# Scripted start-up schedule, split staging of the first weight block, and single-chunk tiles for the whole last group in a chunked matmul-and-scan kernel

A Trainium2 kernel in Tile, reviewed for correctness before it was run.

## The reference

~~~python
import numpy as np
def setup_inputs():
    B, S, D = (16, 2048, 1024)
    return {'x': np.random.randn(B, S, D).astype(np.float32), 'w': np.random.randn(D, D).astype(np.float32), 'decay': (0.9 * np.random.rand(D) + 0.05).astype(np.float32)}
def reference(x, w, decay):
    B, S, D = x.shape
    xw = x @ w
    out = np.zeros_like(xw)
    out[:, 0, :] = xw[:, 0, :].copy()
    for t in range(1, S):
        out[:, t, :] = decay[None, :] * out[:, t - 1, :] + xw[:, t, :]
    return out.astype(np.float32)
import numpy as _np_drawn
_drawn = setup_inputs
def setup_inputs():
    _np_drawn.random.seed(47498954)
    return _drawn()
~~~

## The kernel before

This version passed the check below.

~~~python
import dataclasses
from contextlib import ExitStack
import concourse.bass as bass
import concourse.tile as tile
from concourse import mybir
from concourse._compat import with_exitstack
from concourse.masks import make_identity
FP32 = mybir.dt.float32
BF16 = mybir.dt.bfloat16
ALU = mybir.AluOpType
def _ap(ap_obj: bass.AP, new_ap, extra_offset=0):
    return dataclasses.replace(
        ap_obj,
        ap=[list(p) for p in new_ap],
        offset=ap_obj.offset + extra_offset,
    )
@with_exitstack
def kernel_body(
    ctx: ExitStack,
    tc: tile.TileContext,
    x: bass.AP,
    w: bass.AP,
    decay: bass.AP,
    out: bass.AP,
):
    nc = tc.nc
    pin = tc.keep_in_program_order
    B, S, D = x.shape
    assert w.shape == (D, D)
    NQ = 4
    P = 32
    CQ = D // NQ
    K = CQ // P
    M = K // 2
    TL = 512
    NJ = TL // P
    NC = S // TL
    R = K // 2
    CH = D // 2
    CR = CH // NQ
    const = ctx.enter_context(tc.tile_pool(name="const", bufs=1))
    sb = ctx.enter_context(tc.tile_pool(name="sb", bufs=1))
    psp = ctx.enter_context(tc.tile_pool(name="psp", bufs=1, space=bass.MemoryType.PSUM))
    turns = {}
    def ring(pool, name, count, shape, dtype=FP32):
        i = turns[name] = turns.get(name, -1) + 1
        return pool.tile(shape, dtype, name=f"{name}{i % count}")
    def quad(q):
        return slice(q * P, (q + 1) * P)
    chunks = [(b, c * TL) for b in range(B) for c in range(NC)]
    nch = len(chunks)
    groups = [[c, c + 1] for c in range(0, nch, 2)]
    for g in groups:
        assert chunks[g[0]][0] == chunks[g[1]][0]
    dec = const.tile([128, K], FP32, name="dec")
    dec2 = psp.tile([128, 512], FP32, name="dec2")
    wsb = const.tile([128, K, K, NQ, P], BF16, name="wsb")
    wcols = wsb.rearrange("p k (h r) q i -> p k h q r i", h=2)
    def ot_tile(nj):
        return ring(sb, "ot", 4, [128, nj, CR])
    xb_of = {}
    xw_of = {}
    xt_of = {}
    def load(c, q, j0=0, j1=NJ):
        b, t0 = chunks[c]
        if c not in xb_of:
            xb_of[c] = ring(sb, "xb", 3, [128, NJ, CQ], BF16)
        pin(nc.gpsimd.dma_start(
            out=xb_of[c][quad(q), j0:j1],
            in_=_ap(x, [[D, P], [P * D, j1 - j0], [1, CQ]],
                    (b * S + t0 + j0 * P) * D + q * CQ)))
    def turn(c, j0=0, j1=NJ):
        if c not in xw_of:
            xw_of[c] = ring(sb, "xw", 2, [128, M, NJ, P, 2], BF16)
        src = xb_of[c][:, j0:j1].rearrange("p j c -> p (j c)").bitcast(FP32)
        dst = xw_of[c].rearrange("p m j i e -> p (m j i e)").bitcast(FP32)
        pin(nc.vector.transpose(
            out=dst.rearrange("p (m j i) -> p j m i", m=M, i=P)[:, j0:j1],
            in_=src.rearrange("p (j m c) -> p j m c", m=M, c=P)))
    def part(c, copy, m0, m1, j0=0, j1=NJ):
        if c not in xt_of:
            xt_of[c] = ring(sb, "xt", 5, [128, M, 2, TL], BF16)
        src = xw_of[c][:, m0:m1, j0:j1].rearrange("p m j i e -> p m e (j i)")
        pin(copy(out=xt_of[c][:, m0:m1, :, j0 * P:j1 * P], in_=src))
    def matmul(ps, n, k, xt, t0=0, t1=TL, start=0):
        pin(nc.tensor.matmul(
            out=ps[:, t0:t1],
            lhsT=wsb[:, k, n].rearrange("p q i -> p (q i)"),
            rhs=xt[:, k // 2, k % 2, t0:t1],
            start=(k == 0 and t0 == start),
            stop=(k == K - 1),
        ))
    last = {}
    class Tile:
        def __init__(self, g, n, ps, ot):
            self.b, self.t0 = chunks[g[0]]
            self.T = TL * len(g)
            self.n, self.ps, self.ot = n, ps, ot
            self.final = g == [nch - 1]
            if len(g) == 2:
                self.paired = n % R != R - 1
            else:
                self.paired = n % 2 == 0 and not (self.final and n == K - 2)
            self.so = ring(sb, "so", 4, [128, 2 * TL + 2])
            self.prev = None if self.t0 == 0 else last[n]
            if self.t0 + self.T < S:
                last[n] = const.tile([128, 1], FP32, name=f"keep{n}", bufs=2)
                self.keep = last[n]
            else:
                self.keep = None
        def decayed(self, src):
            h = ring(sb, "h", 4, [128, TL])[:, 0:self.T // 2]
            pin(nc.scalar.activation(
                out=h, in_=src, func=mybir.ActivationFunctionType.Copy,
                scale=dec[:, self.n:self.n + 1]))
            return h
        def pair(self):
            if not self.paired:
                return
            T = self.T
            self.xs = ring(sb, "xs", 3, [128, 2 * TL])[:, 0:T]
            pin(nc.scalar.copy(out=self.xs, in_=self.ps))
            g = self.decayed(self.ps[:, 0:T:2])
            if self.prev is None:
                pin(nc.gpsimd.memset(self.so[:, 1:2], 0.0))
            else:
                pin(nc.scalar.copy(out=self.so[:, 1:2], in_=self.prev))
            pin(nc.gpsimd.tensor_tensor(
                out=self.xs[:, 1:T:2], in0=g, in1=self.xs[:, 1:T:2], op=ALU.add))
        def scan(self):
            T, n, so = self.T, self.n, self.so
            if self.paired:
                pin(nc.vector.tensor_tensor_scan(
                    out=so[:, 3:T + 2:2],
                    data0=dec2[:, n:n + 1].to_broadcast([128, T // 2]),
                    data1=self.xs[:, 1:T:2],
                    initial=0.0 if self.prev is None else self.prev,
                    op0=ALU.mult,
                    op1=ALU.add,
                ))
            else:
                parts = self.ps if isinstance(self.ps, tuple) else (self.ps,)
                size = T // len(parts)
                before = 0.0 if self.prev is None else self.prev
                for i, ps in enumerate(parts):
                    t = 2 + i * size
                    pin(nc.vector.tensor_tensor_scan(
                        out=so[:, t:t + size],
                        data0=dec[:, n:n + 1].to_broadcast([128, size]),
                        data1=ps,
                        initial=before,
                        op0=ALU.mult,
                        op1=ALU.add,
                    ))
                    before = so[:, t + size - 1:t + size]
        def complete(self):
            T, so = self.T, self.so
            if self.paired:
                h = self.decayed(so[:, 1:T + 1:2])
                pin(nc.gpsimd.tensor_tensor(
                    out=so[:, 2:T + 2:2], in0=h, in1=self.xs[:, 0:T:2], op=ALU.add))
            if self.keep is not None:
                pin(nc.scalar.copy(out=self.keep, in_=so[:, T + 1:T + 2]))
        def back(self):
            T, n = self.T, self.n
            pin(nc.vector.transpose(
                out=self.ot[:, :, n % R * P:(n % R + 1) * P],
                in_=self.so[:, 2:T + 2].rearrange("p (i t) -> p i t", t=P)))
            if self.final:
                if n % 2:
                    self.store(n - 1, n + 1)
            elif n % R == R - 1:
                self.store(n + 1 - R, n + 1)
        def store(self, n0, n1):
            c0 = n0 % R * P
            size = (n1 - n0) * P
            for q in (0, 2, 1, 3):
                pin(nc.sync.dma_start(
                    out=_ap(out, [[D, P], [P * D, self.T // P], [1, size]],
                            (self.b * S + self.t0) * D + n0 // R * CH + q * CR + c0),
                    in_=self.ot[quad(q), :, c0:c0 + size]))
    room = [ot_tile(2 * NJ).rearrange("p j c -> p (j c)") for _ in range(2)]
    size = M * CH
    stage = {(0, 0): room[0][:, 0:size],
             (0, 1): room[0][:, size:size * 3 // 2].bitcast(BF16),
             (1, 0): room[1][:, 0:size // 2].bitcast(BF16),
             (1, 1): room[1][:, size // 2:size].bitcast(BF16)}
    def load_w(queue, h, e):
        for q in range(NQ):
            pin(queue.dma_start(
                out=stage[h, e][quad(q)].rearrange("p (m d) -> p m d", m=M),
                in_=_ap(w, [[2 * D, P], [2 * P * D, M], [1, CH]],
                        (q * CQ + e) * D + h * CH)))
    def settle(h, e, m, copy):
        src = stage[h, e][:, m * CH:(m + 1) * CH]
        pin(copy(out=wcols[:, 2 * m + e, h],
                 in_=src.rearrange("p (q r i) -> p q r i", q=NQ, r=R)))
    idle = const.tile([128, TL], BF16, name="idle")
    spare = ring(psp, "spare", 1, [128, TL])
    rows = const.tile([128, 2, P], FP32, name="rows")
    pin(nc.vector.memset(idle, 0.0))
    pin(nc.vector.memset(rows, 0.0))
    for _ in range(34):
        pin(nc.tensor.matmul(out=spare, lhsT=idle[:, 0:128], rhs=idle, start=True, stop=True))
    H = NJ // 2
    halves = ((0, H), (H, NJ))
    load_w(nc.sync, 0, 0)
    for q in range(NQ):
        pin(nc.sync.dma_start(
            out=rows[q * P:q * P + R],
            in_=_ap(decay, [[P, R], [CH, 2], [1, P]], q * CR)))
    for j0, j1 in halves:
        for q in range(NQ):
            load(0, q, j0, j1)
    load_w(nc.gpsimd, 0, 1)
    for j0, j1 in halves:
        for q in range(NQ):
            load(1, q, j0, j1)
    load_w(nc.gpsimd, 1, 0)
    load_w(nc.gpsimd, 1, 1)
    for q in range(NQ):
        load(2, q)
    def enter(c, j0, j1):
        turn(c, j0, j1)
        part(c, nc.vector.tensor_copy, 0, 2, j0, j1)
        part(c, nc.scalar.copy, 2, M, j0, j1)
    for e in range(2):
        for m in range(M):
            settle(0, e, m, nc.vector.tensor_copy if m < M // 2 else nc.scalar.copy)
        if e == 0:
            for j0, j1 in halves:
                enter(0, j0, j1)
    cols = const.tile([128, 2, P], FP32, name="cols")
    pin(nc.vector.transpose(out=cols, in_=rows))
    pin(nc.vector.tensor_copy(
        out=dec.rearrange("p (h r) -> p h r", h=2), in_=cols[:, :, 0:R]))
    pin(nc.vector.tensor_tensor(out=dec2[:, 0:K], in0=dec, in1=dec, op=ALU.mult))
    for j0, j1 in halves:
        enter(1, j0, j1)
    for m in range(M):
        settle(1, 0, m, nc.vector.tensor_copy)
    agenda = {}
    loads = []
    def at(step, f, *args):
        agenda.setdefault(step, []).append(lambda: f(*args))
    def turn_and_load(c):
        turn(c)
        if 2 <= c < nch - 3:
            loads.extend((c + 3, q) for q in range(NQ))
    for m in range(M):
        at(0, settle, 1, 1, m, nc.vector.tensor_copy)
    steps = {2: (3, 3, 4), 3: (4, 5, 5), 4: (7, 8, 10)}
    for gi, g in enumerate(groups):
        for l, c in enumerate(g):
            if c > 1:
                ahead = (-7, -6, -4) if l else (-11, -10, -8)
                when = steps.get(c, [gi * K + s for s in ahead])
                at(when[0], turn_and_load, c)
                at(when[1], part, c, nc.scalar.copy, 0, 2)
                at(when[2], part, c, nc.scalar.copy, 2, M)
    waiting = []
    def behind(new):
        if new is not None:
            new.pair()
        before = waiting[-1] if waiting else None
        if before is not None and before.paired:
            before.scan()
        if new is not None and not new.paired:
            new.scan()
        if before is not None:
            before.complete()
        waiting.append(new)
        if len(waiting) == 4:
            waiting.pop(0)
        for tl, lag in ((waiting[0] if len(waiting) == 3 else None, True),
                        (before, False)):
            if tl is not None and tl.paired == lag:
                tl.back()
    loads.extend((c, q) for c in (3, 4) for q in range(NQ))
    slots = [(g, n) for g in groups[:-1] for n in range(K)]
    slots += [(groups[-1], n) for n in range(R)]
    slots += [([c], n) for c in groups[-1] for n in range(R, K)]
    for step, (g, n) in enumerate(slots):
        T = TL * len(g)
        if n % R == 0:
            ot = ot_tile(NJ * len(g))
        if step == 0:
            heads = [ring(psp, "ps", 3, [128, T]) for _ in range(3)]
            firsts = [ps[:, 0:TL] for ps in heads] + [spare]
            for j0, j1 in halves:
                for k in range(0, K, 2):
                    for i in range(R):
                        matmul(firsts[i], i, k, xt_of[0], j0 * P, j1 * P)
            for k in range(1, K, 2):
                for i in range(R):
                    matmul(firsts[i], i, k, xt_of[0])
            for j0, j1 in halves:
                for i in range(2):
                    for k in range(K):
                        matmul(heads[i][:, TL:T], i, k, xt_of[1], j0 * P, j1 * P, j0 * P)
        if step < R:
            if n < 3:
                ps, second = heads[n], heads[n][:, TL:T]
            else:
                second = ring(psp, "ps", 3, [128, TL])
                ps = (spare, second)
            if n >= 2:
                for k in range(K):
                    matmul(second, n, k, xt_of[1])
        else:
            if len(g) == 2 or n % R < 3:
                ps = ring(psp, "ps", 3, [128, T])
            else:
                ps = ring(psp, "spare", 1, [128, TL])
            for k in range(K):
                for l, c in enumerate(g):
                    matmul(ps[:, l * TL:(l + 1) * TL], n, k, xt_of[c])
        behind(Tile(g, n, ps, ot))
        for f in agenda.pop(step, []):
            f()
        for _ in range(2 if len(loads) > NQ else 1):
            if loads:
                load(*loads.pop(0))
    behind(None)
    behind(None)
    assert not agenda and not loads
_INS = ['x', 'w', 'decay']
_OUTS = [((16, 2048, 1024), 'float32')]
def kernel(**inputs):
    import numpy as _np
    import concourse.bacc as _bacc
    import concourse.tile as _tile
    from concourse import mybir as _mybir
    from concourse.bass_utils import run_bass_kernel_spmd as _run
    nc = _bacc.Bacc("TRN2", target_bir_lowering=False, num_devices=1)
    arrays, args = {}, []
    for name in _INS:
        a = _np.ascontiguousarray(inputs[name])
        if a.dtype.kind in "iu":
            a = a.astype(_np.int64)
        arrays[f"in_{name}_dram"] = a
        args.append(nc.dram_tensor(f"in_{name}_dram", a.shape, _mybir.dt.from_np(a.dtype), kind="ExternalInput").ap())
    for i, (shape, dtype) in enumerate(_OUTS):
        dt = _mybir.dt.from_np(_np.dtype(dtype))
        args.append(nc.dram_tensor(f"out_{i}_dram", shape, dt, kind="ExternalOutput").ap())
    with _tile.TileContext(nc) as tc:
        kernel_body(tc, *args)
    r = _run(nc, [arrays], core_ids=[0])
    got = tuple(r.results[0][f"out_{i}_dram"] for i in range(len(_OUTS)))
    return got[0]
~~~

## The change

The change shortens the two ends of the pipeline. At the start, the first weight block is loaded in two pieces so that the first settle and `enter(0, ...)` can begin sooner. The first nine steps follow a hand-written `agenda` of deeds (pair, scan, complete, back, turn, part, settle, load), and later steps are generated by `usual`. At the end, the last group runs entirely as single chunks, and the paired form of the scan is used there for every tile except the last of each four and the second-last tile of the final chunk.

~~~diff
--- before.py
+++ after.py
@@ -96,12 +96,9 @@
             self.b, self.t0 = chunks[g[0]]
             self.T = TL * len(g)
             self.n, self.ps, self.ot = n, ps, ot
             self.final = g == [nch - 1]
-            if len(g) == 2:
-                self.paired = n % R != R - 1
-            else:
-                self.paired = n % 2 == 0 and not (self.final and n == K - 2)
+            self.paired = n % R != R - 1 and not (self.final and n == K - 2)
             self.so = ring(sb, "so", 4, [128, 2 * TL + 2])
             self.prev = None if self.t0 == 0 else last[n]
             if self.t0 + self.T < S:
                 last[n] = const.tile([128, 1], FP32, name=f"keep{n}", bufs=2)
@@ -180,20 +177,22 @@
                             (self.b * S + self.t0) * D + n0 // R * CH + q * CR + c0),
                     in_=self.ot[quad(q), :, c0:c0 + size]))
     room = [ot_tile(2 * NJ).rearrange("p j c -> p (j c)") for _ in range(2)]
     size = M * CH
-    stage = {(0, 0): room[0][:, 0:size],
-             (0, 1): room[0][:, size:size * 3 // 2].bitcast(BF16),
-             (1, 0): room[1][:, 0:size // 2].bitcast(BF16),
-             (1, 1): room[1][:, size // 2:size].bitcast(BF16)}
-    def load_w(queue, h, e):
+    stage = {(0, 0, 0): room[0][:, 0:size // 2],
+             (0, 0, M // 2): room[0][:, size // 2:size * 3 // 4].bitcast(BF16),
+             (0, 1, 0): room[0][:, size:size * 3 // 2].bitcast(BF16),
+             (1, 0, 0): room[1][:, 0:size // 2].bitcast(BF16),
+             (1, 1, 0): room[1][:, size // 2:size].bitcast(BF16)}
+    def load_w(queue, h, e, m0=0, m1=M):
         for q in range(NQ):
             pin(queue.dma_start(
-                out=stage[h, e][quad(q)].rearrange("p (m d) -> p m d", m=M),
-                in_=_ap(w, [[2 * D, P], [2 * P * D, M], [1, CH]],
-                        (q * CQ + e) * D + h * CH)))
+                out=stage[h, e, m0][quad(q)].rearrange("p (m d) -> p m d", m=m1 - m0),
+                in_=_ap(w, [[2 * D, P], [2 * P * D, m1 - m0], [1, CH]],
+                        (q * CQ + m0 * 2 * P + e) * D + h * CH)))
     def settle(h, e, m, copy):
-        src = stage[h, e][:, m * CH:(m + 1) * CH]
+        m0 = M // 2 if (h, e) == (0, 0) and m >= M // 2 else 0
+        src = stage[h, e, m0][:, (m - m0) * CH:(m - m0 + 1) * CH]
         pin(copy(out=wcols[:, 2 * m + e, h],
                  in_=src.rearrange("p (q r i) -> p q r i", q=NQ, r=R)))
     idle = const.tile([128, TL], BF16, name="idle")
     spare = ring(psp, "spare", 1, [128, TL])
@@ -203,16 +202,17 @@
     for _ in range(34):
         pin(nc.tensor.matmul(out=spare, lhsT=idle[:, 0:128], rhs=idle, start=True, stop=True))
     H = NJ // 2
     halves = ((0, H), (H, NJ))
-    load_w(nc.sync, 0, 0)
+    load_w(nc.sync, 0, 0, 0, M // 2)
     for q in range(NQ):
         pin(nc.sync.dma_start(
             out=rows[q * P:q * P + R],
             in_=_ap(decay, [[P, R], [CH, 2], [1, P]], q * CR)))
     for j0, j1 in halves:
         for q in range(NQ):
             load(0, q, j0, j1)
+    load_w(nc.gpsimd, 0, 0, M // 2, M)
     load_w(nc.gpsimd, 0, 1)
     for j0, j1 in halves:
         for q in range(NQ):
             load(1, q, j0, j1)
@@ -223,14 +223,15 @@
     def enter(c, j0, j1):
         turn(c, j0, j1)
         part(c, nc.vector.tensor_copy, 0, 2, j0, j1)
         part(c, nc.scalar.copy, 2, M, j0, j1)
+    for m in range(2):
+        settle(0, 0, m, (nc.vector.tensor_copy, nc.scalar.copy)[m])
+    for j0, j1 in halves:
+        enter(0, j0, j1)
     for e in range(2):
-        for m in range(M):
-            settle(0, e, m, nc.vector.tensor_copy if m < M // 2 else nc.scalar.copy)
-        if e == 0:
-            for j0, j1 in halves:
-                enter(0, j0, j1)
+        for m in range(0 if e else 2, M):
+            settle(0, e, m, (nc.vector.tensor_copy, nc.scalar.copy)[m % 2])
     cols = const.tile([128, 2, P], FP32, name="cols")
     pin(nc.vector.transpose(out=cols, in_=rows))
     pin(nc.vector.tensor_copy(
         out=dec.rearrange("p (h r) -> p h r", h=2), in_=cols[:, :, 0:R]))
@@ -238,49 +239,58 @@
     for j0, j1 in halves:
         enter(1, j0, j1)
     for m in range(M):
         settle(1, 0, m, nc.vector.tensor_copy)
-    agenda = {}
-    loads = []
-    def at(step, f, *args):
-        agenda.setdefault(step, []).append(lambda: f(*args))
+    slots = [(g, n) for g in groups[:-1] for n in range(K)]
+    slots += [([c], n) for c in groups[-1] for n in range(K)]
+    tiles = []
     def turn_and_load(c):
         turn(c)
         if 2 <= c < nch - 3:
             loads.extend((c + 3, q) for q in range(NQ))
-    for m in range(M):
-        at(0, settle, 1, 1, m, nc.vector.tensor_copy)
-    steps = {2: (3, 3, 4), 3: (4, 5, 5), 4: (7, 8, 10)}
-    for gi, g in enumerate(groups):
-        for l, c in enumerate(g):
-            if c > 1:
-                ahead = (-7, -6, -4) if l else (-11, -10, -8)
-                when = steps.get(c, [gi * K + s for s in ahead])
-                at(when[0], turn_and_load, c)
-                at(when[1], part, c, nc.scalar.copy, 0, 2)
-                at(when[2], part, c, nc.scalar.copy, 2, M)
-    waiting = []
-    def behind(new):
-        if new is not None:
-            new.pair()
-        before = waiting[-1] if waiting else None
-        if before is not None and before.paired:
-            before.scan()
-        if new is not None and not new.paired:
-            new.scan()
-        if before is not None:
-            before.complete()
-        waiting.append(new)
-        if len(waiting) == 4:
-            waiting.pop(0)
-        for tl, lag in ((waiting[0] if len(waiting) == 3 else None, True),
-                        (before, False)):
-            if tl is not None and tl.paired == lag:
-                tl.back()
-    loads.extend((c, q) for c in (3, 4) for q in range(NQ))
-    slots = [(g, n) for g in groups[:-1] for n in range(K)]
-    slots += [(groups[-1], n) for n in range(R)]
-    slots += [([c], n) for c in groups[-1] for n in range(R, K)]
+    loads = [(c, q) for c in (3, 4) for q in range(NQ)]
+    deeds = {
+        "P": lambda s: tiles[s].pair(),
+        "S": lambda s: tiles[s].scan(),
+        "C": lambda s: tiles[s].complete(),
+        "B": lambda s: tiles[s].back(),
+        "T": turn_and_load,
+        "X": lambda c: part(c, nc.scalar.copy, 0, 2),
+        "Y": lambda c: part(c, nc.scalar.copy, 2, M),
+        "W": lambda m: settle(1, 1, m, nc.vector.tensor_copy),
+        "L": lambda i: load(*loads.pop(0)) if loads else None,
+    }
+    agenda = {
+        0: "P0 W0 W1 W2 W3 L L",
+        1: "P1 S0 L L",
+        2: "P2 S1 C0 L L",
+        3: "S2 S3 C1 C2 B0 B1 B3 L L",
+        4: "P4 C3 T2 X2 Y2 B2 L",
+        5: "P5 S4 C4 T3 X3 L",
+        6: "P6 S5 C5 Y3 B4 L",
+        7: "S6 S7 C6 B5 L",
+        8: "P8 C7 T4 X4 B6 B7 L",
+    }
+    later = {}
+    for c in range(4, nch):
+        first = c // 2 * K
+        ahead = (7, 6, 4) if c % 2 else (11, 10, 8)
+        for letter, a in zip("TXY", ahead):
+            if c > 4 or letter == "Y":
+                later.setdefault(first - a, []).append(f"{letter}{c}")
+    def usual(s):
+        paired = [t.paired for t in tiles]
+        do = [f"P{s}"] if paired[s] else []
+        if paired[s - 1]:
+            do.append(f"S{s - 1}")
+        if not paired[s]:
+            do.append(f"S{s}")
+        do.append(f"C{s - 1}")
+        if paired[s - 2]:
+            do.append(f"B{s - 2}")
+        if not paired[s - 1]:
+            do.append(f"B{s - 1}")
+        return do + later.get(s, []) + ["L"] * (2 if len(loads) > NQ else 1)
     for step, (g, n) in enumerate(slots):
         T = TL * len(g)
         if n % R == 0:
             ot = ot_tile(NJ * len(g))
@@ -314,17 +324,15 @@
                 ps = ring(psp, "spare", 1, [128, TL])
             for k in range(K):
                 for l, c in enumerate(g):
                     matmul(ps[:, l * TL:(l + 1) * TL], n, k, xt_of[c])
-        behind(Tile(g, n, ps, ot))
-        for f in agenda.pop(step, []):
-            f()
-        for _ in range(2 if len(loads) > NQ else 1):
-            if loads:
-                load(*loads.pop(0))
-    behind(None)
-    behind(None)
-    assert not agenda and not loads
+        tiles.append(Tile(g, n, ps, ot))
+        for deed in agenda[step].split() if step in agenda else usual(step):
+            deeds[deed[0]](int(deed[1:] or 0))
+    end = len(slots)
+    for deed in f"C{end - 1} B{end - 1}".split():
+        deeds[deed[0]](int(deed[1:]))
+    assert not loads
 _INS = ['x', 'w', 'decay']
 _OUTS = [((16, 2048, 1024), 'float32')]
 def kernel(**inputs):
     import numpy as _np
~~~

## The check

The check is the build for the chip, then a run in the instruction-level simulator with its race detector on. The run must end, and the outputs must be finite and agree with the reference within bounds. The ways it can end:

A. it passes
B. a data race: two accesses to the same memory (SBUF, PSUM or DRAM) that nothing orders, a PSUM bank conflict among them
C. a semaphore race: a wait that different increments can meet, or an increment or clear that is not ordered with a wait and can change what the wait sees
D. deadlock or hang: instructions wait on each other for ever, whether the build finds the cycle, the simulator stops, or the run times out
E. NaN or inf turns up in an output or on the way
F. wrong values: finite, but they differ from the reference by more than the check allows
G. a read of memory that was never written or still holds another tile's data, or an access out of bounds
H. the build refuses the kernel: no space, an operand or instruction that the hardware rules do not allow, or a check of the builder such as low-precision accumulation
I. the chip stops the program with an error

## The review, before the run

**Output tile `ot` of steps 0–3 (least trusted place).** All four tiles share the `ot` made at step 0. `back` of tile n transposes into columns `n % R * P` onward. For n = 3 it also runs `self.store(n + 1 - R, n + 1)`, which reads `ot[quad(q), :, 0:128]`.

- The agenda gives `3: "S2 S3 C1 C2 B0 B1 B3 L L"` and `4: "P4 C3 T2 X2 Y2 B2 L"`, so B3 comes before B2.
- When the store is issued, columns 0:64 and 96:128 are written and columns 64:96 are not. B2's transpose is traced afterwards, so it only becomes a write that waits for the store. Nothing makes the store wait for B2.
- No later store covers this block. `out[0, 0:1024, q*128+64 : q*128+96]` therefore receives whatever the slot held.
- The ring has used ot0 and ot1 for `room`, so this tile is ot2. Its bytes are fresh and filled with NaN, and no earlier tile owned them.
- The old `behind` issued the lagging paired tile's back before the unpaired one. `usual` keeps that order, and so does `8: "... B6 B7 L"`. Only step 3 breaks it.

**Chunk 4's transposed input.** For c = 4, `first` = 16 and `ahead` = (11, 10, 8). Only Y passes `if c > 4 or letter == "Y"`, so `later[8] = ["Y4"]`.

- Step 8 is a key of `agenda`, and `agenda[step].split() if step in agenda else usual(step)` never consults `later[8]`. The string for step 8 has T4 and X4 but no Y4.
- `xt_of[4][:, 2:4]` is thus never written. The matmuls with k = 4..7 at steps 16–23 read it, also from a fresh slot (xt4).
- The old `assert not agenda` would have caught a lost entry. The new `assert not loads` does not.

Both places are ordered accesses to bytes nobody has written, so neither is a race.

**Rings, checked in trace order.**
- `so` (4): P4 needs B0 (step 3), P5 needs B1 (3), P6 needs B2 (4), S7 needs B3 and C3 (3, 4), P8 needs B4 (6). Safe.
- `xs` (3, paired tiles only): P4 needs C0 (2), P5 C1 (3), P6 C2 (3), P8 C4 (5). Safe.
- `h` (4): each is consumed inside its own deed. Safe.
- `ps` (3) and `spare`: each is read by P or S of its own step. Step 3's `second` reuses tile 0's slot, which P0 read at step 0. Safe.
- PSUM holds 3×2 + 1 + 1 = 8 banks, which the Trainium skill's PSUM page gives as the total. It fits.
- `xw` (2): T4 (8) follows Y2 (4), T5 (9) follows Y3 (6). Safe.
- `xt` (5): X5 (10) follows chunk 0's last matmul (7). Safe.
- `xb` (3): the load of c + 3 is queued by T(c). The first eight loads drain in steps 0–3, chunk 5 is complete at step 7 before T5 at 9, and chunk 6 is complete at step 10 before T6 at 13. The queue is empty near step 233, so the assert holds.

These orders leave no slot cycle.

**Weight staging.** (0,0,0) holds 1024 fp32 for m = 0, 1. (0,0,2) holds 512 fp32 words as 1024 bf16 for m = 2, 3. The pieces of `room[0]` are disjoint. The row offset `q * CQ + m0 * 2 * P + e` is right. The bf16 piece is loaded from `nc.gpsimd`; the skill's DMA page ties casting to that path. `W0..W3` at step 0 precede the first use at step 4.

**Tail.** There are 264 slots. Chunk 62 keeps its state for chunk 63 through `keep{n}`. In the final chunk B(n−1) precedes B(n) for each two-tile store, and the last tile is closed by `C{end-1} B{end-1}`. Safe.

**Numerics.** The paired recurrence is unchanged. Using it on more single chunks should not move the error much.

The first faulty act is the step-3 store reading never-written SBUF. If that is reported only through the NaN it carries, the result would be named E.

Chances: A 2%, B 1%, C 1%, D 2%, E 32%, F 3%, G 57%, H 1%, I 1%.

Forecast: G

## The result

The version read memory that it had not written, or went out of bounds.

~~~text
RuntimeError: Attempt to read data for sbuf tensor ot2_187 (id: 20) accessed memory that's partially uninitialized
~~~

## The repair

A later version passed the same check. Against the failing version:

~~~diff
--- before.py
+++ after.py
@@ -92,10 +92,10 @@
         ))
     last = {}
     class Tile:
-        def __init__(self, g, n, ps, ot):
+        def __init__(self, g, n, ps, ot, there):
             self.b, self.t0 = chunks[g[0]]
             self.T = TL * len(g)
-            self.n, self.ps, self.ot = n, ps, ot
+            self.n, self.ps, self.ot, self.there = n, ps, ot, there
             self.final = g == [nch - 1]
             self.paired = n % R != R - 1 and not (self.final and n == K - 2)
             self.so = ring(sb, "so", 4, [128, 2 * TL + 2])
@@ -163,11 +163,11 @@
             pin(nc.vector.transpose(
                 out=self.ot[:, :, n % R * P:(n % R + 1) * P],
                 in_=self.so[:, 2:T + 2].rearrange("p (i t) -> p i t", t=P)))
-            if self.final:
-                if n % 2:
-                    self.store(n - 1, n + 1)
-            elif n % R == R - 1:
-                self.store(n + 1 - R, n + 1)
+            self.there.add(n)
+            size = 2 if self.final else R
+            n0 = n // size * size
+            if self.there.issuperset(range(n0, n0 + size)):
+                self.store(n0, n0 + size)
         def store(self, n0, n1):
             c0 = n0 % R * P
             size = (n1 - n0) * P
@@ -270,13 +270,12 @@
         7: "S6 S7 C6 B5 L",
         8: "P8 C7 T4 X4 B6 B7 L",
     }
-    later = {}
-    for c in range(4, nch):
+    later = {10: ["Y4"]}
+    for c in range(5, nch):
         first = c // 2 * K
         ahead = (7, 6, 4) if c % 2 else (11, 10, 8)
         for letter, a in zip("TXY", ahead):
-            if c > 4 or letter == "Y":
-                later.setdefault(first - a, []).append(f"{letter}{c}")
+            later.setdefault(first - a, []).append(f"{letter}{c}")
     def usual(s):
         paired = [t.paired for t in tiles]
         do = [f"P{s}"] if paired[s] else []
@@ -293,7 +292,7 @@
     for step, (g, n) in enumerate(slots):
         T = TL * len(g)
         if n % R == 0:
-            ot = ot_tile(NJ * len(g))
+            ot, there = ot_tile(NJ * len(g)), set()
         if step == 0:
             heads = [ring(psp, "ps", 3, [128, T]) for _ in range(3)]
             firsts = [ps[:, 0:TL] for ps in heads] + [spare]
@@ -325,7 +324,7 @@
             for k in range(K):
                 for l, c in enumerate(g):
                     matmul(ps[:, l * TL:(l + 1) * TL], n, k, xt_of[c])
-        tiles.append(Tile(g, n, ps, ot))
+        tiles.append(Tile(g, n, ps, ot, there))
         for deed in agenda[step].split() if step in agenda else usual(step):
             deeds[deed[0]](int(deed[1:] or 0))
     end = len(slots)
~~~

## Which parts matter

Each of these was run through the same check:

- only the part of the repair at lines 273 to 274 (from `later = {}`) of the failing version: read memory that it had not written, or went out of bounds, as before
- only the part of the repair at lines 278 to 279 (from `if c > 4 or letter == "Y":`) of the failing version: read memory that it had not written, or went out of bounds, as before
- only the part of the repair at lines 296 to 296 (from `ot = ot_tile(NJ * len(g))`) of the failing version: read memory that it had not written, or went out of bounds, as before
- the repair without its part at lines 166 to 170 (from `if self.final:`) of the failing version: read memory that it had not written, or went out of bounds, as before
- the repair without its part at lines 273 to 274 (from `later = {}`) of the failing version: read memory that it had not written, or went out of bounds ("RuntimeError: Attempt to read data for sbuf tensor xt4_510 (id: 68) accessed memory that's uninitialized")
- the repair without its part at lines 278 to 279 (from `if c > 4 or letter == "Y":`) of the failing version: passed the check

## Why

Two separate faults are in the change. Both read SBUF bytes that no instruction has written, and the printed message comes from the first.

**Fault 1: the store is bound to a tile number, and the hand-written order breaks the assumption behind it.** `back` stores a block of R = 4 tiles when it reaches the last tile number: `elif n % R == R - 1:` then `self.store(n + 1 - R, n + 1)`. That is right only if the other three tiles have already been transposed into `ot`.

The new agenda says `3: "S2 S3 C1 C2 B0 B1 B3 L L"` and `4: "P4 C3 T2 X2 Y2 B2 L"`. At step 3, B0, B1 and B3 write columns 0:32, 32:64 and 96:128, and B3 then issues the stores of columns 0:128. Columns 64:96 belong to tile 2, whose B2 is traced only at step 4.

Dependencies follow trace order, so B2's transpose can only wait for the stores. The stores cannot wait for it. The two `room` tiles take `ot0` and `ot1`, so the `ot` made at step 0 is `ot2`, on its first use. A quarter of what the store reads was never written, which gives "sbuf tensor ot2_187 ... accessed memory that's partially uninitialized".

**Fault 2: Y4 is lost.** For c = 4, `first` is 16 and `ahead` is (11, 10, 8). The filter `if c > 4 or letter == "Y":` keeps only Y4, at step 16 − 8 = 8. Step 8 is a key of `agenda`, and `agenda[step].split() if step in agenda else usual(step)` never calls `usual` there, so `later[8]` is not read.

`xt_of[4][:, 2:M]` therefore stays unwritten. The matmuls with k = 4..7 read it from step 16 on, so this fault lies behind the first.

**What the repair does.**
- Lines 166 to 170 replace the tile-number test with `self.there.issuperset(range(n0, n0 + size))`. Each `back` records its tile, and the block is stored by whichever back completes it. For the first block that is B2 at step 4. Without this part the run still fails as before, so it is needed.
- Lines 273 to 274 become `later = {10: ["Y4"]}` and `for c in range(5, nch):`. Step 10 is no agenda key, so `usual(10)` emits Y4 before step 16. Without this part the run fails on `xt4_510`, the fifth `xt` tile, which is chunk 4. With only this part, fault 1 remains and the run fails as before.
- Lines 278 to 279 drop a filter that is always true once c starts at 5. The repair without this part passes, so it is only tidying.
- The new `there` parameter, the set made beside each `ot`, and the changed `Tile(...)` call only carry the set to `back`. Line 296 alone changes nothing.

These are cures: the missing writes now come before the reads. The check is not weakened.

A smaller repair of fault 1 would keep the old store test and move B3 after B2 in step 4. Tile 3's `so` slot is next needed at step 7. This is not run.

The evidence does not show which of the four store DMAs stopped the run. No message is printed for the run without lines 166 to 170, so that it stopped at the same store is read from the code.

## On a chip

By the code, it would do harm: the first block's columns 64:96 of each quadrant would go to DRAM as stale SBUF bytes and no later store would replace them, and half of chunk 4's contraction would use stale operands. The result would be wrong outputs with nothing in the kernel to signal them. No run on a chip is shown, and what such SBUF bytes hold is not stated.

## The review in hindsight

The review was right and found both faults. The deciding step was setting the agenda strings for steps 3 and 4 beside the store condition in `back`: "B3 comes before B2", so "columns 0:64 and 96:128 are written and columns 64:96 are not". It then counted the `ot` ring past the two `room` tiles to `ot2` on first use, which is the tensor in the message.

It also worked out `later[8] = ["Y4"]` and saw that step 8 never reads `later`. The run without the repair's lines 273 to 274 confirms this by failing on `xt4`.

It put the store ahead of the matmuls as the first faulty act, which the printed message bears out. The 32% kept for E was a doubt about how the simulator would report the read, not about the cause.

## What to carry to other kernels

When a computed order of steps is replaced by a hand-written table, list every action that fires on "the last index" and check that the table really puts that index last; recording completed members in a set and testing that all are there, as the repair does, removes the dependence on which index comes last. When a table overrides a generator for some steps, check that everything the generator had queued for those steps appears in the table, and assert that nothing queued is left over. After finding one such fault, keep tracing: here a second unwritten read stood behind the first, and a run reported it by name only once the first was repaired.
